# A change to a kernel

A Trainium2 kernel in raw Bass. Each change is traced through the code before it is run; then its result is given, and at the end why.

## The inputs

From the reference program:

~~~python
D_MODEL = 1024
BATCH = 1
SEQ = 512
DEPTH = 2
HEAD_DIM = 64
ROPE_THETA = 500000.0
ROT_DIMS = HEAD_DIM // 4
NORM_EPS = 1e-6
D_FF = 2816
Q_BLOCK = 128
MASK_BIG = 1e30
NSA_HEADS = 8
NSA_KV_GROUPS = 2
NSA_HPG = NSA_HEADS // NSA_KV_GROUPS
CMP_LEN = 32
CMP_STRIDE = 16
CMP_HIDDEN = 2 * HEAD_DIM
SEL_LEN = 64
SEL_TOPN = 16
SEL_LOCAL = 2
WIN_LEN = 512
DIL_HEADS = 8
DIL_PAIRS = ((128, 1), (512, 4), (2048, 16))
MLA_HEADS = 16
MLA_Q_RANK = 256
MLA_KV_RANK = 128
MLA_NOPE = 64
MLA_ROPE = 32
MLA_V = 64
NSA_Q_W = NSA_HEADS * HEAD_DIM
NSA_KV_W = NSA_KV_GROUPS * HEAD_DIM
NSA_GATE_W = 3 * NSA_HEADS
DIL_W = DIL_HEADS * HEAD_DIM
EVEN_IN_SPLITS = (NSA_Q_W,) + (NSA_KV_W,) * 6 + (NSA_GATE_W,) + (DIL_W,) * 3
EVEN_IN_W = sum(EVEN_IN_SPLITS)
EVEN_OUT_W = NSA_Q_W + DIL_W
MLA_IN_W = MLA_Q_RANK + MLA_KV_RANK + MLA_ROPE
N_EVEN = (DEPTH + 1) // 2
N_ODD = DEPTH // 2
CTX_LEN = 256
GRID_W = 64
N_MIXERS = 3
MIXER_POOL = 0
MIXER_ATTN = 1
MIXER_RET = 2
ATTN_HEADS = 8
def setup_inputs(seed=0):
    out = dict(first_inputs(seed))
    for name, value in second_inputs(seed + 1).items():
        if name != "x":
            out[name + "_2"] = value
    return out
def setup_inputs(seed=0):
    import zlib
    import numpy as np
    out = dict(_drawn_inputs(seed))
    spreads = {}
    factors = {'ffn1_norm': 4.299,
     'ffn2_norm': 4.75,
     'mix_norm': 6.912,
     'nsa_cmp_pos_k': 8.0,
     'nsa_cmp_pos_v': 2.686,
     'mla_q_norm': 8.0,
     'mla_kv_norm': 8.0,
     'final_norm': 2.759,
     'ctx_2': 5.181,
     'ada_b_2': 3.743,
     'pool_b_2': 8.0,
     'pool_scale_2': 3.966,
     'attn_q_gain_2': 8.0,
     'attn_k_gain_2': 8.0,
     'ffn_conv_b_2': 32.722}
    for name, (base, spread) in spreads.items():
        noise = np.random.default_rng([zlib.crc32(name.encode()), seed]).standard_normal(out[name].shape)
        drawn = base * np.exp(spread * noise) if base else spread * noise
        out[name] = jnp.asarray(drawn.astype(out[name].dtype))
    for name, factor in factors.items():
        out[name] = (out[name] * factor).astype(out[name].dtype)
    return out
~~~

## The kernel

This version passes the check below. Parts that the changes do not touch are left out, as marked.

~~~python
from contextlib import ExitStack
import concourse.bass as bass
from concourse import mybir
import numpy as np
F32 = mybir.dt.float32
F32R = mybir.dt.float32r
ALU = mybir.AluOpType
ACT = mybir.ActivationFunctionType
AX = mybir.AxisListType
P = 128
D_MODEL = 1024
KT = D_MODEL // P
# ... lines 13 to 16 left out
HD = 64
# ... lines 18 to 21 left out
CHUNK = 1024
EPS = 1e-6
CMP_LEN, CMP_STRIDE = 32, 16
N_CMP = SEQ // CMP_STRIDE - CMP_LEN // CMP_STRIDE + 1
# ... lines 26 to 39 left out
def rotation(rows, cos, sin, heads):
    cos[:], sin[:] = 1.0, 0.0
    for first, half, ang in heads:
# ... lines 43 to 45 left out
        for d in range(half):
            rows[first + half + d, first + d] = -1.0
            rows[first + d, first + half + d] = 1.0
# ... lines 49 to 79 left out
VECTOR_GROUPS = []
# ... lines 81 to 97 left out
        self.sem, self.planned = sem, 0
    def plan(self, n):
        first = self.planned
        self.planned += n
        return first
class Phase:
    def __init__(self, kind, first=0, n=0, half=0, norm=None, stream=None, mod=None, layer=None, wg=None, wu=None, wd=None,
                 xT=None, x_sig=None, T=None, xin=0, units=0, full=False, per_t=0, tab_in=0, work=None, mask=None, dim=0, heads=None,
                 later=(), ada=None):
        self.kind = kind
        self.first, self.n, self.half, self.norm, self.stream, self.mod, self.layer, self.wg = first, n, half, norm, stream, mod, layer, wg
# ... lines 109 to 115 stand in the diff
          "mla_w_ukv", "mla_w_out", "final_norm", "c_2", "ctx_2", "c_ctx_2", "ada_w_2", "ada_b_2", "norm_w_2",
          "pool_w_2", "pool_b_2", "pool_scale_2", "attn_w_qkv_2", "attn_q_gain_2", "attn_k_gain_2", "attn_w_o_2",
          "ffn_w_up_2", "ffn_conv_w_2", "ffn_conv_b_2", "ffn_w_down_2")
def build(nc, w, tables, out):
    ctx = ExitStack()
    with ctx:
        def sem(name):
# ... lines 123 to 136 left out
        w_raw = sb("w_raw", [P, SLOTS, CHUNK], F32)
        w_hi = sb("w_hi", [P, SLOTS, CHUNK], F32R)
        w_lo = sb("w_lo", [P, SLOTS, CHUNK], F32R)
# ... lines 140 to 149 left out
        ada = sb("ada", [P, 2, 2, 48], F32)
# ... lines 151 to 158 left out
        cond = sb("cond", [P, 2, KT], F32)
# ... lines 160 to 173 left out
        ada_raw = arena("ada_raw", [P, 3, CHUNK], F32, 53248)
        ada_acc = arena("ada_acc", [P, 2, 3 * CHUNK], F32, 65536)
        ada_turned = arena("ada_turned", [P, CHUNK], F32, 53248)
# ... lines 177 to 235 left out
        class PoolTiles:
            def __init__(self, tag, T, at, hi_at, lo_at):
                self.into = arena("pool_in" + tag, [P, 2, T + 2 * PAD], F32, at)
                self.sums = arena("pool_sum" + tag, [P, 2, T + 2 * PAD], F32, at + 8 * (T + 2 * PAD))
                self.out = arena("pool_out" + tag, [P, 2, T], F32, at + 16 * (T + 2 * PAD))
# ... lines 241 to 260 left out
        ada_full = [sem(f"ada_full{i}") for i in range(3)]
        ada_used = sem("ada_used")
# ... lines 263 to 265 left out
        x_done = sem("x_done")
# ... lines 267 to 282 left out
        trc_s = sem("trc_s")
# ... lines 284 to 344 left out
        phases = []
        bank_half = [0]
        def phase(kind, widths, **what):
            ph = Phase(kind, first=len(chunks), n=len(widths), half=bank_half[0], **what)
            ph.before = phases[-1] if phases else None
            chunks.extend(widths)
            phases.append(ph)
# ... lines 352 to 361 left out
        def x_state(stream):
            return {"x": (x_T, x_done, SEQ), "ctx": (ctx_T, c_done, CTX)}[stream]
        def norm_plan(ph, adds=KT - 1):
# ... lines 365 to 369 left out
        def side_plan(mod=None):
            side = Phase("side", mod=mod, xin=c_done.planned)
# ... lines 372 to 376 left out
        def pool_plan(tiles, v, sig, xT, T):
# ... lines 378 to 381 left out
            st.xin, st.pt0 = sig.planned, pt_s.plan(KT)
            sig.plan(KT)
            return st
        def ffn_phase(kind, wg, wu, wd, stream="x", side=None, pooled_sums=False, **what):
            ph = phase(kind, [CHUNK] * (3 * FT + (2 if kind == "conv_ctx" else 0)), wg=wg, wu=wu, wd=wd, stream=stream, **what)
            ph.xT, ph.x_sig, ph.T = x_state(stream)
            ph.xin = ph.x_sig.planned
            ph.hid = hid_ctx if kind == "conv_ctx" else hid
            if side is not None:
                ph.side = side_plan(*side)
            if kind != "conv_ctx":
                norm_plan(ph, KT if pooled_sums else KT - 1)
# ... lines 394 to 400 stand in the diff
            ph.x_sig.plan(KT)
            if kind in ("conv_ffn", "conv_ctx"):
                ph.cv0, ph.cx0 = conv_s.plan(2 * FT), cx_s.plan(2 * FT)
            bank_half[0] ^= 4
            return ph
        def vec(name, i=0, n=1):
            g, row, _ = VECTORS[name]
            return cols[:, g, row + i:row + i + n]
        x_done.plan(KT)
# ... lines 410 to 413 left out
        trc_s.plan(len(VECTOR_GROUPS))
# ... lines 415 to 423 left out
        def out_plan(ph, hi, lo):
# ... lines 425 to 428 left out
            x_done.plan(KT)
            bank_half[0] ^= 4
        def even_phase():
            ph = phase("even", [CHUNK] * 8 + [560] * 4 + [CHUNK] * 12 + [CHUNK] * 8, norm=("mix_norm", 0))
            ph.xT, ph.x_sig, ph.T, ph.xin = x_T, x_done, SEQ, x_done.planned
# ... lines 434 to 444 left out
            def pair(f, rows):
                return F_hi(f)[rows, :], F_r[rows, f, :]
            def head(f_q, f_k, side, v, out, need, gate=None):
                rows = slice(HD * side, HD * side + HD)
                return dict(q=pair(f_q, rows), k=pair(f_k, rows), v=v, out=out, gate=gate, need=ph.qk0 + need)
# ... lines 450 to 470 left out
        def mla_phase():
            ph = phase("mla", [832] * 4 + [768] * 4 + [CHUNK] * 2 + [CHUNK] * 8, norm=("mix_norm", 8))
            ph.xT, ph.x_sig, ph.T, ph.xin = x_T, x_done, SEQ, x_done.planned
# ... lines 474 to 485 left out
        def pool_phase():
            ph = phase("pool", [CHUNK] * 2)
            ph.xin = x_done.planned
# ... lines 489 to 491 left out
        for l in range(2):
            ffn_phase("ffn", w["ffn1_w_gate"][l], w["ffn1_w_up"][l], w["ffn1_w_down"][l],
                      norm=("ffn1_norm", 8 * l), ada=(l, 0, 2), side=((), None)[l])
# ... lines 495 to 498 left out
            ffn_phase("ffn", w["ffn2_w_gate"][l], w["ffn2_w_up"][l], w["ffn2_w_down"][l],
                      norm=("ffn2_norm", 8 * l), ada=(l, 3, 2 - l), side=(None, ((0, 1, 1),))[l])
        phases[-1].pool_out = pooled
        def v_at(first, it, step):
            return first if it is None else it * step + first
        def attn_phase():
            ph = phase("attn", [CHUNK] * 16 + [CHUNK] * 8)
            ph.x_sig, ph.xin = x_done, x_done.planned
            ph.ctx = conv_x.side
            ph.ctx.T = CTX
            ph.lat = Phase("lat", xT=x_T, x_sig=x_done, T=SEQ, xin=x_done.planned, mod=(1, 0, 0), half=ph.half)
# ... lines 510 to 533 left out
        prior = phases[-1]
        conv_c = conv_phase(0, "ctx", 1, "conv_ctx")
        conv_c.input = prior.side
        conv_c.xdone0 = x_done.planned
        xs = Phase("x_pool", xin=x_done.planned)
        xs.sq0, xs.sum0, xs.ss0, xs.root0, xs.rstd0 = sq_s.plan(2 * KT), sum_s.plan(2 * KT), ss_s.plan(2), root_s.plan(2), rstd_s.plan(2)
        x_done.plan(KT)
        conv_c.xs = xs
        conv_c.pool = pool_plan(tiles_x, 0, x_done, x_T, SEQ)
        conv_c.mm0 = pool_mm_s.plan(6)
        conv_x = conv_phase(0, "x", 0, side=((1, 0, 1),), pooled_sums=True)
        conv_x.ready = True
        conv_x.ss_bank = conv_x.half
        conv_x.nrm0, conv_x.aff0 = nrm_s.plan(KT), aff_s.plan(KT)
        conv_c.after = conv_x
# ... lines 549 to 551 left out
        ph = phase("store", [])
        ph.xin = x_done.planned
        ph.tv0, ph.vt0 = tv_s.plan(8), vt_s.plan(8)
# ... lines 555 to 575 left out
                        values += 1
                    group.append(item)
                items.append(group)
            return items
        def ctx_down(b, k):
            return b + 2 * FT + 1 + k + (k >= 2)
        for i, ph in enumerate(phases):
# ... lines 583 to 588 stand in the diff
            def load(dst, src, what):
                sp.dma_start(dst, src).then_inc(what.sem, 16)
                what.plan(16)
            def load_rows(name, ap):
                g, row, n = VECTORS[name]
                load(vec_rows[row:row + n, g, :], ap, load_v if g == 0 else load_c)
            def chunk(n, src, it=None, step=0, shape=None):
                s = n % SLOTS
                if it is not None or n >= SLOTS:
                    sp.wait_ge(lo_made.sem, v_at(n - SLOTS + 1, it, step))
# ... lines 599 to 602 left out
                sp.dma_start(dst, src).then_inc(raw_full[s].sem, 16)
# ... lines 604 to 634 left out
            for ph in phases:
# ... lines 636 to 647 left out
                elif ph.kind in ("ffn", "conv_ffn"):
                    wg = ph.wg.rearrange("(k p) f -> p k f", p=P)
                    wu = ph.wu.rearrange("(k p) f -> p k f", p=P)
                    def gate_up(f, it=None):
                        at = bass.ds(v_at(f * P, it, 2 * P), P)
                        chunk(b + 2 * f, wg[:, :, at], it, 4)
# ... lines 654 to 668 stand in the diff
                        gate_up(1, i)
                        if ph.ada is not None:
                            ada_load(1, i)
                            ada_load(2, i)
                    with sp.Fori(9, FT // 2) as i:
                        gate_up(0, i)
                        gate_up(1, i)
                    first = b + 2 * FT
                    with sp.Fori(0, (FT - 2) // 4) as i:
                        for u in range(4):
                            chunk(first + u, ph.wd[bass.ds(i * (4 * P) + u * P, P), :], i, 4)
                    for k in (FT - 2, FT - 1):
                        chunk(first + k, ph.wd[k * P:(k + 1) * P, :])
                elif ph.kind == "even":
                    win = w["ev_w_in"][0].rearrange("(k p) f -> p k f", p=P)
                    for c in range(24):
# ... lines 685 to 687 left out
                        if c == 3:
                            sp.wait_ge(x_done.sem, ph.xin)
                            for dst, name, rows in ((rope[:, 0, :], "rope_cos", P), (rope[:, 1, :], "rope_sin", P),
# ... lines 691 to 696 left out
                                sp.dma_start(dst, tables[0:rows, a:a + width]).then_inc(tab_s.sem, 16)
                    for k in range(4):
                        chunk(b + 24 + k, w["ev_w_out"][0][k * P:(k + 1) * P, :])
                    sp.wait_ge(w_used.sem, b + 24)
                    for kv, name in enumerate(("nsa_cmp_k_w1", "nsa_cmp_v_w1")):
                        src = w[name][0].rearrange("(l d) h -> d l h", d=HD)
                        for g in range(2):
                            sp.dma_start(w1[HD * g:HD * g + HD, kv, :, :], src).then_inc(w1_s.sem, 16)
                    sp.dma_start(w2[:, 0, :], w["nsa_cmp_k_w2"][0]).then_inc(w1_s.sem, 16)
                    sp.dma_start(w2[:, 1, :], w["nsa_cmp_v_w2"][0]).then_inc(w1_s.sem, 16)
                    for k in range(4, KT):
                        chunk(b + 24 + k, w["ev_w_out"][0][k * P:(k + 1) * P, :])
                elif ph.kind == "mla":
# ... lines 710 to 712 left out
                    sp.wait_ge(x_done.sem, ph.xin)
                    for dst, name in ((rope_mla[:, 0, :], "mla_cos"), (rope_mla[:, 1, :], "mla_sin"),
                                      (swap_mla[:, :], "mla_swap"), (mask_mla[:, :], "causal")):
                        a, width = TABLES[name]
                        sp.dma_start(dst, tables[:, a:a + width]).then_inc(tab_s.sem, 16)
# ... lines 718 to 720 left out
                    for c in range(2):
                        chunk(b + 8 + c, w["mla_w_ukv"][0][:, c * CHUNK:(c + 1) * CHUNK])
                    for k in range(KT):
                        chunk(b + 10 + k, w["mla_w_out"][0][k * P:(k + 1) * P, :])
                elif ph.kind == "pool":
                    for c in range(2):
                        chunk(b + c, pool_w[:, 4 * c:4 * c + 4, :])
                elif ph.kind == "attn":
                    src = w["attn_w_qkv_2"][0].rearrange("(k p) f -> p k f", p=P)
                    for c in range(16):
# ... lines 731 to 733 left out
                        if c == 3:
                            sp.wait_ge(x_done.sem, ph.xin)
                            for dst, name in ((grid[:, 0, :], "grid_cos"), (grid[:, 1, :], "grid_sin"),
                                              (swap_att[:, :], "grid_swap"), (zeros[:, :], "zeros")):
                                a, width = TABLES[name]
                                sp.dma_start(dst, tables[:, a:a + width]).then_inc(tab_s.sem, 16)
                    for k in range(KT):
                        chunk(b + 16 + k, w["attn_w_o_2"][0][k * P:(k + 1) * P, :])
                elif ph.kind == "store":
                    dst = out[0].rearrange("(c p) f -> p c f", p=P)
                    for k in range(0, KT, 2):
                        sp.wait_ge(vt_s.sem, ph.vt0 + k + 2)
                        sp.dma_start(dst[:, :, k * P:(k + 2) * P], x_out[:, :, k * P:(k + 2) * P]).then_inc(out_s.sem, 16)
                    sp.wait_ge(out_s.sem, 16 * 4)
        @block.tensor
        def _(pe):
# ... lines 750 to 754 left out
            def w_ready(n, it=None, step=0):
                pe.wait_ge(lo_made.sem, v_at(n + 1, it, step))
            def rows_to_columns(g, bank):
                rows = VECTOR_GROUPS[g]
                nc.tensor.transpose(ps[:, bank, 0:rows], vec_rows[0:rows, g, :], ident[0:rows, 0:rows]).then_inc(tr_s.sem, 1)
# ... lines 760 to 763 left out
            for k in range(KT):
                if k % 4 == 0:
                    pe.wait_ge((load_x, load_y)[k // 4].sem, (load_x, load_y)[k // 4].planned)
                if k >= 4:
                    pe.wait_ge(x_done.sem, k - 3)
# ... lines 769 to 771 left out
            def late_turns():
                pe.wait_ge(load_c.sem, load_c.planned)
                for g in range(1, len(VECTOR_GROUPS)):
                    if g == 4:
                        pe.wait_ge(trc_s.sem, 2)
                    rows_to_columns(g, 5 + (g - 1) % 3)
                for k in range(KT):
                    turn = k + 4
                    if turn - 3 < 4:
                        pe.wait_ge(trc_s.sem, turn - 1)
# ... lines 782 to 784 left out
            def attention(at):
# ... lines 786 to 840 left out
                for u in range(at.units):
                    if u == 0:
                        turn_(0, 0)
                    for j in range(per_t):
# ... lines 845 to 849 left out
                        elif u + 1 < at.units:
# ... lines 851 to 882 left out
            def fold_ada(prev, bank, taken=True):
                pe.wait_ge(ada_parts.sem, prev.part0 + 3 * prev.ada[2])
# ... lines 885 to 890 left out
                if taken:
                    pe.wait_ge(trc_s.sem, prev.trc0 + 1)
# ... lines 893 to 907 left out
            for ph in phases:
                b = ph.first
                if ph.kind == "even":
                    half = ph.half
                    for g in range(6):
# ... lines 913 to 916 left out
                        for j in range(4):
# ... lines 918 to 920 left out
                            for kk in range(2):
# ... lines 922 to 924 left out
                                for t in range(3 if g == 2 else 4):
                                    if (g, k) == (0, 0):
                                        pe.wait_ge(x_done.sem, ph.xin - KT + t + 1)
# ... lines 928 to 1006 left out
                elif ph.kind == "mla":
                    half = ph.half
                    for j in range(4):
                        n = b + j
                        w_ready(n)
                        for kk in range(2):
                            k = 2 * j + kk
                            pe.wait_ge(a_lo_s.sem, ph.al0 + k + 1)
                            for t in range(4):
                                at, width = ((0, P), (P, P), (2 * P, P), (320, 96))[t]
                                if k == 0:
                                    pe.wait_ge(x_done.sem, ph.xin - KT + t + 1)
# ... lines 1019 to 1090 left out
                elif ph.kind == "pool":
                    for m in range(KT):
                        if m % 2 == 0:
                            pe.wait_ge(x_done.sem, ph.xin - KT + 5 + m // 2)
# ... lines 1095 to 1099 left out
                elif ph.kind == "attn":
# ... lines 1101 to 1151 left out
                    pe.wait_ge(x_done.sem, ph.xin - KT + 4)
                    for g in range(4):
                        T = CTX if g == 0 else SEQ
                        ready, ready0 = (c_lo_s, ph.ctx.lo0) if g == 0 else (a_lo_s, ph.lat.al0)
# ... lines 1156 to 1161 left out
                        for j in range(4):
                            n = b + 4 * g + j
                            w_ready(n)
                            for kk in range(2):
                                k = 2 * j + kk
                                pe.wait_ge(ready.sem, ready0 + k + 1)
# ... lines 1168 to 1181 left out
                elif ph.kind == "store":
                    for k in range(KT):
                        pe.wait_ge(x_done.sem, ph.xin - KT + k + 1)
                        if k == 0:
                            pe.wait_ge(x_done.sem, ph.xin)
# ... lines 1187 to 1191 left out
                if ph.kind in ("ffn", "conv_ffn", "conv_ctx"):
# ... lines 1193 to 1196 left out
                    def gate_up(f, it=None, peeled=False):
                        for side in range(2):
                            n = b + 2 * f + side
                            w_ready(n, it, 4)
                            s = n % SLOTS
                            bank = ps[:, half + 2 * (f % 2) + side, 0:T]
                            if side == 0 and f >= 2:
                                pe.wait_ge(free.sem, v_at(free0 + per * (f - 1), it, 2 * per))
                            for k in range(KT):
                                if peeled and side == 0:
                                    if ph.kind == "conv_ctx":
                                        pe.wait_ge(c_lo_s.sem, ph.input.lo0 + k + 1)
                                    else:
                                        pe.wait_ge(a_lo_s.sem, ph.al0 + k + 1)
                                last = three(bank, w_hi[:, s, k * P:(k + 1) * P], w_lo[:, s, k * P:(k + 1) * P],
                                             a_hi[:, k, 0:T], a_lo[:, k, 0:T], k == 0, k == KT - 1)
                            last.then_inc(w_used.sem, 1)
                    if ph.kind == "conv_ctx":
                        pe.wait_ge(x_done.sem, ph.xdone0 - KT + 2)
                        gate_up(0, peeled=True)
                        pe.wait_ge(x_done.sem, ph.xdone0 - KT + 4)
                        for f in range(1, FT):
                            gate_up(f)
                            if f == 2:
                                pe.wait_ge(x_done.sem, ph.xdone0)
# ... lines 1222 to 1253 left out
                        pe.wait_ge(trc_s.sem, ph.before.trc0 + 1)
# ... lines 1255 to 1267 left out
                    if ph.kind == "ffn":
                        if ph.pool_out is not None:
                            pe.wait_ge(pt_s.sem, ph.pool_out.pool.pt0 + 2)
# ... lines 1271 to 1288 left out
                    def down(k, it=None, first=False):
                        n = b + 2 * FT + k
                        w_ready(n, it, 4)
                        pe.wait_ge(h_lo_s.sem, v_at(ph.hl0 + k + 1, it, 4))
# ... lines 1293 to 1323 left out
        def split_hi(act, n, it=None, step=0):
# ... lines 1325 to 1327 left out
            act.wait_ge(raw_full[s].sem, v_at(16 * (n // SLOTS + 1), it, 16 * step // SLOTS))
            if it is not None or n >= SLOTS:
                act.wait_ge(w_used.sem, v_at(n - SLOTS + 1, it, step))
# ... lines 1331 to 1336 left out
        def split_lo(dve, n, it=None, step=0):
# ... lines 1338 to 1340 left out
            dve.wait_ge(hi_made.sem, v_at(n + 1, it, step))
# ... lines 1342 to 1350 left out
        def _(act):
            do = nc.scalar.activation
            def gained_input(ph):
                T, x = ph.T, ph.xT
                name, i0 = ph.norm
                for k in range(KT):
                    act.wait_ge(ph.x_sig.sem, ph.xin - KT + k + 1)
# ... lines 1358 to 1360 left out
            def square(ph, k, first=None):
                act.wait_ge(ph.x_sig.sem, ph.xin - KT + k + 1 if first is None else max(first, ph.xin - KT + k + 1))
# ... lines 1363 to 1375 left out
            def side_square(side, k):
                act.wait_ge(c_done.sem, side.xin - KT + k + 1)
# ... lines 1378 to 1390 left out
            def pool_affine(st, k, unit, gain):
# ... lines 1392 to 1395 left out
                do(st.tiles.into[:, k % 2, PAD:PAD + st.T], unit, ACT.Identity, scale=gain,
                   bias=ada[:, l, v, k:k + 1]).then_inc(pi_s.sem, 1)
# ... lines 1398 to 1400 left out
            def pool_result(st, m, t, src):
                v = st.mod[2]
                if m >= 2:
                    act.wait_ge(st.x_sig.sem, st.xin + m - 1)
# ... lines 1405 to 1454 left out
            act.wait_ge(trc_s.sem, 1)
            split_hi(act, 0)
            split_hi(act, 1)
            for ph in phases:
# ... lines 1459 to 1611 left out
                elif ph.kind in ("ffn", "conv_ffn", "conv_ctx"):
# ... lines 1613 to 1640 left out
                    def gated(f, it=None):
                        if ph.kind != "ffn":
                            for side, t in enumerate((t1, t2)):
                                if side == 0 and (f or it is not None):
                                    act.wait_ge(h_s.sem, v_at(ph.h0 + f, it, 2))
                                act.wait_ge(w_used.sem, v_at(b + 2 * f + side + 1, it, 4))
                                do(t[:, 0:T], ps[:, ph.half + 2 * (f % 2) + side, 0:T], ACT.Identity,
                                   scale=conv_column(1, side, f, it), bias=conv_column(3, side, f, it)).then_inc(conv_s.sem, 1)
                                if side == 0:
                                    act.wait_ge(cx_s.sem, v_at(ph.cx0 + 2 * f + 1, it, 4))
                                    do(t1[:, 0:T], t1[:, 0:T], ACT.Silu).then_inc(silu_s.sem, 1)
                        else:
                            act.wait_ge(gate_s.sem, v_at(ph.g0 + f + 1, it, 2))
                            do(t1[:, 0:T], t1[:, 0:T], ACT.Silu).then_inc(silu_s.sem, 1)
                    def hidden_hi(k, it=None):
                        act.wait_ge(h_s.sem, v_at(ph.h0 + k + 1, it, 4))
                        if k >= 2 and ph.kind == "conv_ctx":
                            act.wait_ge(w_used.sem, ctx_down(b, k - 2) + 1)
                        elif (k or it is not None) and ph.kind != "conv_ctx":
                            act.wait_ge(w_used.sem, v_at(b + 2 * FT + k - 1, it, 4))
# ... lines 1661 to 1663 left out
                    def step(f, it=None):
                        split_hi(act, b + 2 * f + 2, it, 4)
                        split_hi(act, b + 2 * f + 3, it, 4)
                        if f == FT - 1:
                            hidden_hi(0)
                        gated(f, it)
                    def beside(f):
                        xs, st = ph.xs, ph.pool
                        for k in (2 * f - 2, 2 * f - 1) if f <= 4 else ():
                            act.wait_ge(x_done.sem, xs.xin - KT + k + 1)
# ... lines 1674 to 1722 left out
                    if ph is phases[0]:
                        for v, name in enumerate(("c_2", "c_ctx_2")):
                            do(cond[:, v, :], vec(name, 0, KT), ACT.Silu).then_inc(cond_s.sem, 1)
# ... lines 1726 to 1736 left out
                    with act.Fori((FT - 2) // 2 - 1, (FT - 2) // 2) as i:
                        step(1, i)
                        step(2, i)
                    step(FT - 1)
# ... lines 1741 to 1747 left out
                    else:
                        with act.Fori(0, (FT - 2) // 4) as i:
# ... lines 1750 to 1756 left out
        def _(dve):
# ... lines 1758 to 1769 left out
            def gained_rest(ph):
                for k in range(KT) if ph is phases[0] else (KT - 1,):
# ... lines 1772 to 1820 left out
            def modulation(l, s_, n):
# ... lines 1822 to 1824 left out
                v.scalar_tensor_tensor(mod[:, l, s_, 0:n, :], ada[:, l, 0:n, 24 * s_ + 8:24 * s_ + 16], 1.0, gain,
                                       ALU.add, ALU.mult).then_inc(md_s.sem, 1)
            def take_ada(prev, bank):
                l, g0, n = prev.ada
# ... lines 1829 to 1831 left out
                v.tensor_tensor(ada[:, l, 0:n, 8 * g0:8 * g0 + 24], ps[:, bank, 0:24 * n].rearrange("p (c j) -> p c j", c=n), bias,
                                ALU.add).then_inc(trc_s.sem, 1)
            def inverse_root(ph):
                if ph.before is not None and ph.before.ada is not None:
                    take_ada(ph.before, (ph.half + 5) % 8)
                    l, g0, _ = ph.before.ada
                    if (l, g0) == (0, 3):
                        dve.wait_ge(trc_s.sem, ph.before.trc0 + 1)
# ... lines 1840 to 1843 left out
                        v.tensor_tensor(pool_ab[:, :, 0, :], ada[:, 0, :, 16:24], gain, ALU.mult).then_inc(md_s.sem, 1)
# ... lines 1845 to 1847 left out
                    if (l, g0) == (1, 0):
                        dve.wait_ge(trc_s.sem, ph.before.trc0 + 1)
# ... lines 1850 to 1859 left out
            def attention(at, split0=0):
# ... lines 1861 to 1903 left out
                for u in range(at.units):
                    more = u + 1 < at.units
                    for j in range(0, per_t, 2):
# ... lines 1907 to 1910 left out
                        elif more:
# ... lines 1912 to 1917 left out
            def rest_out(ph, n0):
# ... lines 1919 to 1935 left out
                for m in range(KT):
# ... lines 1937 to 1941 left out
                    if ph.kind == "attn":
                        v.scalar_tensor_tensor(x_T[:, m, :], src, ada[:, 1, 0, 16 + m:17 + m], x_T[:, m, :], ALU.mult, ALU.add)\
                         .then_inc(x_done.sem, 1)
                    else:
                        v.tensor_tensor(x_T[:, m, :], src, x_T[:, m, :], ALU.add).then_inc(x_done.sem, 1)
                    if ph.next is not None and m >= 1:
                        gained_tile(ph.next, m - 1)
            own(v.memset(ones[:, :], 1.0))
            own(v.memset(eps[:, 0:1], EPS))
            own(v.memset(eps[:, 1:2], EPS * EPS))
            dve.wait_ge(load_x.sem, load_x.planned)
# ... lines 1953 to 1962 stand in the diff
                v.tensor_copy(cols[:, g, 0:rows], ps[:, bank, 0:rows]).then_inc(trc_s.sem, 1)
            for k in range(KT):
                dve.wait_ge(tr_s.sem, k + 1)
                v.tensor_copy(x_T[:, k, :], ps[:, 4 + k % 4, :]).then_inc(x_done.sem, 1)
            take_columns(0, KT + 1, 3)
            def late_takes():
# ... lines 1969 to 1975 left out
            for ph in phases:
                b = ph.first
                if ph.kind == "even":
# ... lines 1979 to 2018 left out
                    for g in range(2):
                        rows, n = slice(HD * g, HD * g + HD), slice(32 * g, 32 * g + N_CMP)
                        dve.wait_ge(ca_s.sem, ph.ca0 + 5 + g)
                        last = v.tensor_tensor(kc_lo[rows, n], ps[rows, g, 0:N_CMP], kc_hi[rows, n].bitcast(F32), ALU.subtract)
                    last.then_inc(cd_s.sem, 1)
                    dve.wait_ge(cm_s.sem, ph.cm0 + 9)
                    for c in range(4):
                        rows = slice(32 * c, 32 * c + 32)
                        last = v.tensor_copy(vc[rows, :, c * HD:(c + 1) * HD], ps[rows, 2, 0:P].rearrange("p (g d) -> p g d", g=2))
# ... lines 2028 to 2071 left out
                elif ph.kind == "pool":
                    gained_rest(phases[phases.index(ph) + 1])
                    split_lo(dve, b + 2)
                    split_lo(dve, b + 3)
                elif ph.kind == "attn":
                    items = attn_items()
                    v.tensor_scalar(att_gain[:, :], vec("attn_q_gain_2"), -P ** -0.5, None, ALU.mult).then_inc(md_s.sem, 1)
                    def heads(g):
                        for i, item in enumerate(items[g]):
                            T, r = item["T"], item["norm"]
                            if r is None:
                                continue
# ... lines 2084 to 2100 left out
                    def values(g):
                        for i, item in enumerate(items[g]):
                            if item["norm"] is not None:
                                continue
# ... lines 2105 to 2129 left out
                elif ph.kind == "mla":
# ... lines 2131 to 2182 left out
                elif ph.kind in ("ffn", "conv_ffn", "conv_ctx"):
                    T, x, half = ph.T, ph.xT, ph.half
                    if ph.kind == "ffn":
# ... lines 2186 to 2190 left out
                        if ph.pool_out is not None:
                            st = ph.pool_out.pool
# ... lines 2193 to 2196 left out
                    else:
                        if ph.kind == "conv_ffn" and not ph.ready:
# ... lines 2199 to 2203 left out
                    def conv_column(j, side, f, it):
                        at = 2 * P + (ph.layer * 3 + j) * 2 * FT + side * FT + f
                        return cols[:, :, :].rearrange("p a b -> p (a b)")[:, bass.ds(v_at(at, it, 2), 1)]
                    def convolved(f, it):
                        for side, (t, mid, mid0) in enumerate(((t1, gate_s, ph.g0), (t2, up_s, ph.u0))):
                            src = ps[:, half + 2 * (f % 2) + side, :]
                            dve.wait_ge(conv_s.sem, v_at(ph.cv0 + 2 * f + side + 1, it, 4))
                            v.scalar_tensor_tensor(t[:, 1:T], src[:, 0:T - 1], conv_column(0, side, f, it), t[:, 1:T],
                                                   ALU.mult, ALU.add).then_inc(mid.sem, 1)
                            dve.wait_ge(mid.sem, v_at(mid0 + f + 1, it, 2))
                            v.scalar_tensor_tensor(t[:, 0:T - 1], src[:, 1:T], conv_column(2, side, f, it), t[:, 0:T - 1],
                                                   ALU.mult, ALU.add).then_inc(cx_s.sem, 1)
                    def scaled(f, it):
                        f2 = half + 2 * (f % 2)
                        if f or it is not None:
                            dve.wait_ge(h_s.sem, v_at(ph.h0 + f, it, 2))
                        dve.wait_ge(w_used.sem, v_at(b + 2 * f + 1, it, 4))
                        v.tensor_tensor(t1[:, 0:T], ps[:, f2, 0:T], rstd[:, 0:T], ALU.mult).then_inc(gate_s.sem, 1)
                        dve.wait_ge(w_used.sem, v_at(b + 2 * f + 2, it, 4))
                        v.tensor_tensor(t2[:, 0:T], ps[:, f2 + 1, 0:T], rstd[:, 0:T], ALU.mult).then_inc(up_s.sem, 1)
                        dve.wait_ge(up_s.sem, v_at(ph.u0 + f + 1, it, 2))
                    def gated(f, it=None):
                        if ph.kind == "ffn":
                            scaled(f, it)
                        else:
                            convolved(f, it)
                            dve.wait_ge(cx_s.sem, v_at(ph.cx0 + 2 * f + 2, it, 4))
                        dve.wait_ge(silu_s.sem, v_at(ph.silu0 + f + 1, it, 2))
                        if it is None:
                            v.tensor_tensor(ph.hid[:, f, 0:T], t1[:, 0:T], t2[:, 0:T], ALU.mult).then_inc(h_s.sem, 1)
                        else:
                            v.tensor_tensor(hid[:, bass.ds(it * 2 + f, 1), 0:T], t1[:, 0:T].unsqueeze(1), t2[:, 0:T].unsqueeze(1),
                                            ALU.mult).then_inc(h_s.sem, 1)
                    def hidden_lo(k, it=None):
                        dve.wait_ge(h_hi_s.sem, v_at(ph.hh0 + k + 1, it, 4))
# ... lines 2239 to 2241 left out
                        else:
                            v.tensor_tensor(hs_lo[:, k % 2, 0:T].unsqueeze(1), hid[:, bass.ds(it * 4 + k, 1), 0:T],
                                            hs_hi[:, k % 2, 0:T].bitcast(F32).unsqueeze(1), ALU.subtract).then_inc(h_lo_s.sem, 1)
                    def step(f, it=None):
                        split_lo(dve, b + 2 * f + 2, it, 4)
                        split_lo(dve, b + 2 * f + 3, it, 4)
                        if f == FT - 1:
                            hidden_lo(0)
# ... lines 2250 to 2258 stand in the diff
                        xs, st = ph.xs, ph.pool
                        if f == 3:
                            take_ada(ph.before, (half + 6) % 8)
                            dve.wait_ge(trc_s.sem, ph.before.trc0 + 1)
                            modulation(1, 1, 1)
                        if f == 4:
# ... lines 2265 to 2278 left out
                        for k in (2 * f - 36, 2 * f - 35) if f >= 18 else ():
                            dve.wait_ge(pool_unit_s.sem, st.unit0 + k + 1)
                            v.scalar_tensor_tensor(x_T[:, k, :], x_T[:, k, :], vec("final_norm", k), x_rstd[:, 1, :],
                                                   ALU.mult, ALU.mult).then_inc(x_done.sem, 1)
                    def beside_down(k):
                        st, nx = ph.pool, ph.after
                        for m in range(2 * (k - 1), 2 * (k - 1) + 4) if k in (1, 3) else ():
                            dve.wait_ge(pt_s.sem, st.pt0 + m + 1)
                            v.tensor_tensor(x_T[:, m, :], x_T[:, m, :], (t1, t2)[m % 2][:, :], ALU.add).then_inc(x_done.sem, 1)
# ... lines 2288 to 2293 left out
                    if ph.kind == "conv_ctx":
                        gated(0)
                        for f in range(1, FT):
                            step(f)
# ... lines 2298 to 2307 left out
                        for m in range(KT):
# ... lines 2309 to 2311 left out
                                dve.wait_ge(w_used.sem, b + ph.n)
                            v.scalar_tensor_tensor(ctx_T[:, m, :], ps[:, half + m // 2, CTX * (m % 2):CTX * (m % 2) + CTX],
                                                   ada[:, 0, 1, 40 + m:41 + m], ctx_T[:, m, :], ALU.mult, ALU.add).then_inc(c_done.sem, 1)
                        continue
                    gated(0)
                    if ph is phases[0]:
                        late_takes()
# ... lines 2319 to 2327 stand in the diff
                        step(2, i)
                        if ph.ada is not None:
                            ada_row(1, i)
                            ada_row(2, i)
                    with dve.Fori(8, (FT - 2) // 2) as i:
                        step(1, i)
                        step(2, i)
                    step(FT - 1)
                    def ada_turns(i):
                        if i >= ph.ada[2] * 3:
                            return
# ... lines 2339 to 2345 stand in the diff
                                        AX.X, ALU.add).then_inc(ada_parts.sem, 1)
                    if ph.side is not None:
                        side_inverse(ph.side)
                    beneath = ph.side is not None and ph.side.mod is not None
                    if ph.ada is not None or beneath:
                        for u in range(FT - 2):
                            split_lo(dve, b + 2 * FT + 2 + u)
# ... lines 2353 to 2357 left out
                            if ph.ada is not None and u % 3 == 2:
                                ada_turns(u // 3)
                    else:
                        with dve.Fori(0, (FT - 2) // 4) as i:
# ... lines 2362 to 2367 left out
                    for m in range(KT):
# ... lines 2369 to 2372 left out
                        gain = 0.5 if ph.kind == "ffn" else ada[:, ph.layer, ph.mod[2], 40 + m:41 + m]
                        v.scalar_tensor_tensor(x[:, m, :], ps[:, (half + 4 + m) % 8, 0:T], gain, x[:, m, :],
                                               ALU.mult, ALU.add).then_inc(ph.x_sig.sem, 1)
                        if ph.next is not None and m >= 1:
                            gained_tile(ph.next, m - 1)
        @block.gpsimd
        def _(pool):
# ... lines 2380 to 2425 left out
            for ph in phases:
# ... lines 2427 to 2429 left out
                elif ph.kind == "conv_ctx":
# ... lines 2431 to 2441 left out
                elif ph.kind == "attn":
# ... lines 2443 to 2448 left out
                elif ph.kind == "even":
# ... lines 2450 to 2453 left out
                elif ph.kind == "mla":
# ... lines 2455 to 2487 left out
~~~

## The check

Each version is built for the chip and then run in the instruction-level simulator with its race detector on. The run must end, and the outputs must be finite and agree with the reference within bounds. A version can fail by a data race, a semaphore race, a deadlock, NaN or inf, wrong values, a read of memory that it has not written, or a refusal by the build. The simulator fills memory that was never written with NaN and refuses most reads of bytes that still belong to an earlier tile.

## Change 1, to the kernel above

~~~diff
--- before.py
+++ after.py
@@ -109,7 +109,7 @@
         self.wu, self.wd, self.xT, self.x_sig, self.T, self.xin, self.units, self.full = wu, wd, xT, x_sig, T, xin, units, full
         self.per_t, self.tab_in, self.work, self.mask, self.dim, self.heads, self.later = per_t, tab_in, work, mask, dim, heads, later
         self.ada, self.before = ada, None
-        self.side, self.pool, self.pool_out, self.ready, self.next = None, None, None, False, None
+        self.side, self.pool, self.pool_out, self.ready, self.next, self.last_ada = None, None, None, False, None, None
 INPUTS = ("x", "ffn1_norm", "ffn1_w_gate", "ffn1_w_up", "ffn1_w_down", "ffn2_norm", "ffn2_w_gate", "ffn2_w_up",
           "ffn2_w_down", "mix_norm", "ev_w_in", "ev_w_out", "nsa_cmp_pos_k", "nsa_cmp_pos_v", "nsa_cmp_k_w1",
           "nsa_cmp_k_w2", "nsa_cmp_v_w1", "nsa_cmp_v_w2", "mla_w_in", "mla_q_norm", "mla_kv_norm", "mla_w_uq",
@@ -394,7 +394,7 @@
             ph.g0, ph.u0, ph.silu0 = gate_s.plan(FT), up_s.plan(FT), silu_s.plan(FT)
             ph.h0, ph.hh0, ph.hl0 = h_s.plan(FT), h_hi_s.plan(FT), h_lo_s.plan(FT)
             if ph.ada is not None:
-                ph.used0, ph.full0 = ada_used.plan(27), ada_full[0].plan(16 * 8)
+                ph.used0, ph.full0 = ada_used.plan(24), ada_full[0].plan(16 * 8)
                 ph.turn0, ph.part0 = ada_turn.plan(3 * ph.ada[2]), ada_parts.plan(3 * ph.ada[2])
                 ph.sum0_ada, ph.trc0 = ada_sum.plan(1), trc_s.plan(1)
             ph.d0 = down_s.plan(KT - 1)
@@ -583,6 +583,9 @@
             following = [x for x in phases[i + 1:] if x.kind != "pool"][:1]
             ph.next = following[0] if following and following[0].kind in ("ffn", "even", "mla") else None
         phases[-1].next = None
+        modulating = [ph for ph in phases if ph.ada is not None]
+        for ph, last_ada in zip(modulating[1:], modulating):
+            ph.last_ada = last_ada
         block = ctx.enter_context(nc.Block())
         @block.sync
         def _(sp):
@@ -654,15 +657,24 @@
                         chunk(b + 2 * f + 1, wu[:, :, at], it, 4)
                     def ada_load(u, i):
                         l, g0, _ = ph.ada
-                        sp.wait_ge(ada_used.sem, v_at(ph.used0 + u + 1 - 3, i, 3))
-                        rows = w["ada_w_2"][l].rearrange("(k p) f -> p k f", p=P)[:, bass.ds(v_at(-1, i, 1), 1), :]
+                        if i is not None:
+                            sp.wait_ge(ada_used.sem, v_at(ph.used0 + u + 1 - 6, i, 3))
+                        elif u == 0 and ph is not phases[0]:
+                            sp.wait_ge(trc_s.sem, ph.last_ada.trc0 + 1)
+                        rows = w["ada_w_2"][l].rearrange("(k p) f -> p k f", p=P)[:, bass.ds(0 if i is None else v_at(-1, i, 1), 1), :]
                         at = (g0 + u) * CHUNK
                         sp.dma_start(ada_raw[:, u, :].unsqueeze(1), rows[:, :, at:at + CHUNK]).then_inc(ada_full[u].sem, 16)
                     for f in range(2):
                         gate_up(f)
                     if ph is phases[0]:
                         late_loads()
-                    with sp.Fori(1, 9) as i:
+                    gate_up(2)
+                    gate_up(3)
+                    if ph.ada is not None:
+                        ada_load(0, None)
+                        ada_load(1, None)
+                        ada_load(2, None)
+                    with sp.Fori(2, 9) as i:
                         gate_up(0, i)
                         if ph.ada is not None:
                             ada_load(0, i)
@@ -1953,10 +1965,6 @@
             own(v.tensor_tensor(fold[:, :], ident[:, 0:32], ident[:, 32:64], ALU.add))
             own(v.tensor_tensor(fold[:, :], fold[:, :], ident[:, 64:96], ALU.add))
             own(v.tensor_tensor(fold[:, :], fold[:, :], ident[:, 96:128], ALU.add))
-            def clear_ada(n):
-                for u in range(3):
-                    v.memset(ada_acc[:, 0:n, u * CHUNK:(u + 1) * CHUNK], 0.0).then_inc(ada_used.sem, 1)
-            clear_ada(2)
             def take_columns(g, n, bank):
                 dve.wait_ge(tr_s.sem, n)
                 rows = VECTOR_GROUPS[g]
@@ -2250,9 +2258,13 @@
                         gated(f, it)
                     def ada_row(u, it):
                         dve.wait_ge(ada_full[u].sem, v_at(ph.full0 + 16, it, 16))
-                        dve.wait_ge(ada_used.sem, v_at(ph.used0 + u + 1, it, 3))
+                        if it is not None:
+                            dve.wait_ge(ada_used.sem, v_at(ph.used0 + u + 1 - 3, it, 3))
                         for c in range(ph.ada[2]):
                             acc = ada_acc[:, c, u * CHUNK:(u + 1) * CHUNK]
+                            if it is None:
+                                last = v.tensor_scalar(acc, ada_raw[:, u, :], cond[:, c, 0:1], None, ALU.mult)
+                                continue
                             last = v.scalar_tensor_tensor(acc, ada_raw[:, u, :], cond[:, c, bass.ds(it, 1)], acc, ALU.mult, ALU.add)
                         last.then_inc(ada_used.sem, 1)
                     def beside(f):
@@ -2319,9 +2331,14 @@
                         dve.wait_ge(cond_s.sem, 2)
                         own(v.tensor_tensor(x_scale[:, :], vec("final_norm", 0, KT), vec("final_norm", 0, KT), ALU.mult))
                         own(v.tensor_scalar(x_scale[:, :], x_scale[:, :], EPS, None, ALU.add))
-                    elif ph.ada is not None:
-                        clear_ada(ph.ada[2])
-                    with dve.Fori(0, 8) as i:
+                    step(1)
+                    if ph.ada is not None:
+                        ada_row(0, None)
+                    step(2)
+                    if ph.ada is not None:
+                        ada_row(1, None)
+                        ada_row(2, None)
+                    with dve.Fori(1, 8) as i:
                         step(1, i)
                         if ph.ada is not None:
                             ada_row(0, i)
@@ -2339,7 +2356,7 @@
                         c, u = divmod(i, 3)
                         if i:
                             dve.wait_ge(ada_parts.sem, ph.part0 + i)
-                        dve.wait_ge(ada_used.sem, ph.used0 + 27)
+                        dve.wait_ge(ada_used.sem, ph.used0 + 24)
                         v.transpose(ada_turned[:, :], ada_acc[:, c, u * CHUNK:(u + 1) * CHUNK]).then_inc(ada_turn.sem, 1)
                         dve.wait_ge(ada_turn.sem, ph.turn0 + i + 1)
                         v.tensor_reduce(ada_part[:, c, 32 * u:32 * u + 32], ada_turned[:, :].rearrange("p (b q) -> p b q", q=32),
~~~

### Trace

1. Hunks in order.
   - `Phase` gains `last_ada`.
   - `ada_used.plan(27)` becomes `plan(24)`.
   - A loop links each phase with `ada` to the preceding one.
   - SP: `ada_load` accepts `i=None`, with a changed `ada_used` wait or a `trc_s` wait. `gate_up(2)`, `gate_up(3)` and three loads are peeled, and the loop starts at 2.
   - DVE: `clear_ada` and its initial call go.
   - DVE: `ada_row` accepts `it=None`, writing `ada_acc` by `tensor_scalar`.
   - DVE: `step(1)`, `step(2)` and three rows are peeled, the per-phase clear goes, and the loop starts at 1.
   - `ada_turns` waits for `used0 + 24`.

2. Linking. The printed `ada=` phases are ffn1(0), ffn2(0), ffn1(1) and ffn2(1), so `last_ada` is None only for the first. `elif u == 0 and ph is not phases[0]` never reads it there. The loop rebinds `ph` in `build`, but the preceding `for i, ph in enumerate(phases)` already rebinds it, and the printed engine bodies bind their own.

3. Count of `ada_used`. The old 27 was three clears plus 8 × 3 rows. Now there is one peeled trip and `Fori(1, 8)`, seven trips: 8 × 3 = 24, each row ending in one `then_inc(ada_used.sem, 1)`. The plan and the `ada_turns` wait both say 24.

4. Loads per slot. The peeled load takes row 0. `Fori(2, 9)` gives `v_at(-1, i, 1)` = 1 at i=2, 4 at i=5, 7 at i=8. That is eight loads, matching `plan(16 * 8)`. On DVE the peeled row waits for `full0 + 16`; it=1 waits for `full0 + 32`, it=7 for `full0 + 128`. `cond` columns are 0, then 1 to 7. Row and column agree.

5. Is a raw slot overwritten before its row is read? SP waits for `used0 + u + 1 - 6 + 3*i`. At i=2 that is `used0 + 1, 2, 3` for u = 0, 1, 2. DVE's peeled order is row 0, 1, 2, so each value is exactly the completion of that slot's read. At i=5 it is `used0 + u + 10`, the row of it=3, which consumed the load of i=4. At i=8 it is `used0 + u + 19`, the row of it=6. Only DVE increments this semaphore, so no other increment can meet the wait.

6. Accumulation. At it=1, `used0 + u + 1 - 3 + 3` is `used0 + u + 1`, the peeled write of the same `acc`; at it=7 it is `used0 + u + 19`, the row of it=6. With two `c` values only the last instruction increments, and for the first the next instruction on DVE is the signalled one. The Trainium skill's VectorE page says a same-engine read after write needs a semaphore or an intervening instruction. Between a trip's `c=0` write and its next read stand the `c=1` write and DVE's own wait for its signal, so this closes.

7. Does anything now read `acc` unwritten? The removed memset supplied zeros. The `it is None` branch writes `acc` in full, all 1024 columns for each `c` in `ph.ada[2]`, and never reads it. `ada_turns` covers the same `c` and `u`. `tensor_scalar` with a [P,1] fp32 scalar, SBUF to SBUF, is legal; `cond` is awaited by `dve.wait_ge(cond_s.sem, 2)` in phase 0 before the rows.

8. The waits that left with the clear. The old load waited for the clear, which stood on DVE after `gated(0)`. `ada_raw` spans 53248 to 65536, `ada_turned` 53248 to 57344, `ada_acc` 65536 to 90112. Could the peeled load overwrite `ada_turned` of the preceding modulation? The chain is transpose, reduce, which increments `ada_parts`, PE `fold_ada` after all parts, then `take_ada`, which increments `trc_s`. SP's `trc0 + 1` therefore stands after every use of `ada_turned` and `ada_acc`. Loads u=1 and 2 follow that wait on SP. Rows wait for those loads, so overwriting `acc` is ordered too.

9. Could even, mla or pool still use those arena bytes when ffn2 loads them? The trc wait alone only reaches the start of even or mla. SP has also issued chunk b+7, though. Slots must repeat over a loop step of 4 chunks (`s = n % SLOTS` is fixed in the body), so `SLOTS` is at most 4. Chunk b+7 waits for `lo_made` ≥ b+4 or more. The low split of b+3 waits for `hi_made` b+4, and that high split waits for `w_used` ≥ b. The last chunk of the preceding phase has then been multiplied: the output projection is finished, with the attention data it depends on. Arena addresses of those phases are left out, but buffers feeding that projection are ordered before the load. A buffer used only by the tail after it cannot be excluded from the printed lines.

10. Phase 0 has no wait before the peeled load. It follows chunk 7, hence `lo_made` ≥ 4, which stands on DVE after the `x_T` copies. The old load followed chunk 5 and a clear issued before those copies, so the new one comes later. The first `ada_acc` write also moves later. This leaves no earlier access.

11. Can SP's trc wait deadlock? For ffn1(1), `take_ada` runs in its own `inverse_root`, needed for `rstd` before `gated(0)`. SP has then issued chunks b to b+7, more than tile 0 needs. Chunk b+7 needs only the split of b+3, before `step(1)`. For ffn2 the take is in even or mla, already passed. DVE's `step(1)` needs b+4 and b+5, issued before the wait. `ada_row(0, None)` then needs the load, which needs trc from earlier on the same queue. There is no cycle.

12. Peeled steps. `step(1)` splits b+4 and b+5, `step(2)` b+6 and b+7; the loop at it=1 begins with b+8 and f=3. Trips 1 to 7 and 8 to 9 end at f=20, then `step(FT - 1)`. SP's f = 0 to 3 plus i = 2 to 10 ends at 21. `gated(1)` without `it` uses `ph.hid[:, f]`, which is `hid` in these phases; `conv_column` becomes a constant offset. ACT's counts are absolute, so its unchanged loop matches.

13. Weighing. Counts, indices, slot reuse and first writes agree. The riskiest new access is the first `ada_raw` load in ffn2, no longer behind `gated(0)`; `sp.wait_ge(trc_s.sem, ph.last_ada.trc0 + 1)` together with chunk b+7's `lo_made` wait orders it. What remains is an unseen arena overlap with a tail use. The forecast is that the version passes.

Verdict before the run: it passes the check (chance of passing: 86 in 100).

### Result

The version passed the check. It also gave the right result on a Trainium2 chip.

## Why change 1 passed

A near version read memory that it had not written, or went out of bounds:

~~~text
RuntimeError: Attempt to read data for sbuf tensor ada_part_85 (id: 42) accessed memory that's potentially conflicting with
  - ada_raw_82 (line 130, 
~~~

From that version to this one:

~~~diff
--- before.py
+++ after.py
@@ -110,5 +110,5 @@
         self.per_t, self.tab_in, self.work, self.mask, self.dim, self.heads, self.later = per_t, tab_in, work, mask, dim, heads, later
         self.ada, self.before = ada, None
-        self.side, self.pool, self.pool_out, self.ready, self.next = None, None, None, False, None
+        self.side, self.pool, self.pool_out, self.ready, self.next, self.last_ada = None, None, None, False, None, None
 INPUTS = ("x", "ffn1_norm", "ffn1_w_gate", "ffn1_w_up", "ffn1_w_down", "ffn2_norm", "ffn2_w_gate", "ffn2_w_up",
           "ffn2_w_down", "mix_norm", "ev_w_in", "ev_w_out", "nsa_cmp_pos_k", "nsa_cmp_pos_v", "nsa_cmp_k_w1",
@@ -584,4 +584,7 @@
             ph.next = following[0] if following and following[0].kind in ("ffn", "even", "mla") else None
         phases[-1].next = None
+        modulating = [ph for ph in phases if ph.ada is not None]
+        for ph, last_ada in zip(modulating[1:], modulating):
+            ph.last_ada = last_ada
         block = ctx.enter_context(nc.Block())
         @block.sync
@@ -657,6 +660,6 @@
                         if i is not None:
                             sp.wait_ge(ada_used.sem, v_at(ph.used0 + u + 1 - 6, i, 3))
-                        elif ph is not phases[0]:
-                            sp.wait_ge(x_done.sem, ph.xin)
+                        elif u == 0 and ph is not phases[0]:
+                            sp.wait_ge(trc_s.sem, ph.last_ada.trc0 + 1)
                         rows = w["ada_w_2"][l].rearrange("(k p) f -> p k f", p=P)[:, bass.ds(0 if i is None else v_at(-1, i, 1), 1), :]
                         at = (g0 + u) * CHUNK
~~~

The fragile accesses are the three peeled loads, `ada_load(0, None)` to `ada_load(2, None)`, issued before the tile loop and no longer held by the clear on `ada_used`. They write `ada_raw`, which shares arena bytes with what the preceding modulation still needs. `ada_turned` takes exactly the bytes of load 0, from 53248 to 57344; the address of `ada_part` is left out, but the message shows that a read of it conflicts with `ada_raw`. Parts must survive while `ada_turned` is rewritten for the next one, so the conflict in the message is with load 1 or 2.

The near version waited for `x_done.sem, ph.xin`, which says that the preceding phase wrote its x tiles. A modulation is finished one phase later: `fold_ada` waits for `ada_parts`, then `take_ada` adds the bias to the folded columns and increments `trc_s`. The exposed place is likely the second `ffn1`, which directly follows the first `ffn2`: there `x_done` can be complete while the fold has not yet read `ada_part`. Before either `ffn2`, an even or mla phase lies between.

`sp.wait_ge(trc_s.sem, ph.last_ada.trc0 + 1)` waits for the end of that chain. Loads 1 and 2 stay behind it on the SP queue, so `u == 0` is enough. The rule comes from the code and the message: a load into arena bytes that another engine reads last needs a wait that covers that reader. The removed clear had given that order, standing after `inverse_root` and `gated(0)`.

The trace in hindsight. The forecast was right. Step 8 decided it: it followed transpose, reduce, `fold_ada` and `take_ada` to `trc_s` and found the new wait at the chain's end. It listed `ada_turned` and `ada_acc` but not `ada_part`, the buffer in the near version's message. Step 13 put the main risk in `ffn2`, while the adjacent case that step 11 took up, the second `ffn1`, is the likely exposed one. Step 9's tail use of the arena and step 10's place of the early splits rested on left-out lines, as did step 11's take inside even or mla and its claim that chunk b+7 needs only the split of b+3, which takes `SLOTS` as 4. The simulator's pass settles these doubts for the simulator, and the chip run gave the right result.

To carry over. When a load into reused arena bytes is hoisted ahead of the work that used to delay it, find the last reader of every buffer on those bytes, one phase later included, and check that the new wait, or an earlier one on the same queue, covers that reader's completion and not only the phase's output.
